# A change to a kernel

A Trainium2 kernel in raw Bass. Each change is traced through the code before it is run; then its result is given, and at the end why.

## The inputs

From the reference program:

~~~python
D_MODEL = 1024
BATCH = 1
SEQ = 512
DEPTH = 2
DA_HEADS = 8
DA_HEAD_DIM = 64
DA_WIDTH = DA_HEADS * 2 * DA_HEAD_DIM
SSD_WIDTH = D_MODEL
SSD_HEAD_DIM = 64
SSD_HEADS = SSD_WIDTH // SSD_HEAD_DIM
SSD_GROUPS = 2
SSD_STATE = 128
SSD_CONV = 4
SSD_CHUNK = 128
SSD_CONV_DIM = SSD_WIDTH + 2 * SSD_GROUPS * SSD_STATE
SW_HEADS = 16
SW_KV_HEADS = 2
SW_GQ = SW_HEADS // SW_KV_HEADS
SW_HEAD_DIM = 64
SW_WIDTH = SW_HEADS * SW_HEAD_DIM
SW_KV_WIDTH = SW_KV_HEADS * SW_HEAD_DIM
WINDOW = 128
Q_BLOCK = 128
EPS = 1e-5
N_EVEN = (DEPTH + 1) // 2
N_ODD = DEPTH // 2
EVEN_IN = 4 * DA_WIDTH + SSD_WIDTH + SSD_CONV_DIM + SSD_HEADS
EVEN_SPLITS = [DA_WIDTH, 2 * DA_WIDTH, 3 * DA_WIDTH, 4 * DA_WIDTH,
               4 * DA_WIDTH + SSD_WIDTH, 4 * DA_WIDTH + SSD_WIDTH + SSD_CONV_DIM]
ODD_IN = 2 * SW_WIDTH + 2 * SW_KV_WIDTH
ODD_SPLITS = [SW_WIDTH, SW_WIDTH + SW_KV_WIDTH, SW_WIDTH + 2 * SW_KV_WIDTH]
DEPTH_2 = 1
HEAD_DIM = 64
SB_HEADS = 4
DSA_HEADS = 4
NSA_HEADS = 4
def setup_inputs(seed=0):
    out = dict(first_inputs(seed))
    for name, value in second_inputs(seed + 1).items():
        if name != "x":
            out[name + "_2"] = value
    return out
def setup_inputs(seed=0):
    import zlib
    import numpy as np
    out = dict(_drawn_inputs(seed))
    spreads = {}
    factors = {'conv_b_a': 2.788,
     'ssd_norm_a': 3.955,
     'lambda_q1_a': 8.0,
     'lambda_k1_a': 8.0,
     'lambda_k2_a': 2.8,
     'subln_a': 6.812,
     'norm_c': 7.126,
     'b_in_c': 4.336,
     'cmp_pos_k_2': 8.0,
     'cmp_pos_v_2': 3.475,
     'norm_mem_q_2': 8.0,
     'norm_mem_kv_2': 6.816,
     'sinks_c': 4.913,
     'norm_ffn_2': 8.0}
    for name, (base, spread) in spreads.items():
        noise = np.random.default_rng([zlib.crc32(name.encode()), seed]).standard_normal(out[name].shape)
        drawn = base * np.exp(spread * noise) if base else spread * noise
        out[name] = __import__('jax').numpy.asarray(drawn.astype(out[name].dtype))
    for name, factor in factors.items():
        out[name] = (out[name] * factor).astype(out[name].dtype)
    return out
~~~

## The kernel

This version passes the check below. Parts that the changes do not touch are left out, as marked.

~~~python
import math
from contextlib import ExitStack
import concourse.bass as bass
import numpy as np
from concourse import mybir
F32 = mybir.dt.float32
F32R = mybir.dt.float32r
ALU = mybir.AluOpType
ACT = mybir.ActivationFunctionType
AXX = mybir.AxisListType.X
P = 128
D = 1024
S = 512
NT = S // P
KD = D // P
# ... lines 16 to 23 left out
NFF = FF // P
N_CMP = 31
EPS_A = 1e-5
EPS_B = 1e-6
# ... lines 28 to 48 left out
for _n, _w in [("dt_bias", 16), ("a_log", 16), ("d_skip", 16), ("sinks", 16), ("lq1", 64), ("lk1", 64),
               ("lq2", 64), ("lk2", 64)]:
    ROWS[_n] = (_at, _w)
# ... lines 52 to 58 stand in the diff
for _n, _c in STAGES:
    START[_n] = _at
    _at += _c
N_UNITS = _at
def build(nc, w_dram, x_dram, mem_dram, const_dram, cols_dram, rows_dram, big_dram, out_dram):
    ctx = ExitStack()
    with ctx:
# ... lines 66 to 69 left out
        def at(name, shape, dtype, place):
            return nc.alloc_sbuf_tensor_at(name, shape, dtype, offset=base + 4 * place)
# ... lines 72 to 78 left out
        LINE = 512
# ... lines 80 to 82 left out
        H_PLACE, HL_PLACE = take(KD * S, LINE), take(KD * S, LINE)
        h_hi = at("h_hi", [P, KD, S], F32R, H_PLACE)
        h_lo = at("h_lo", [P, KD, S], F32R, HL_PLACE)
        ARENA = take(26624, LINE)
# ... lines 87 to 89 left out
        scr = sb("scr", [P, 4096], LINE)
# ... lines 91 to 96 left out
        ps = ctx.enter_context(nc.psum_tensor("ps", [P, 8, 512], F32))
# ... lines 98 to 111 left out
        def col(name, i=0, n=1):
            a = COLS[name][0] + i
            return cols[:, a:a + n]
# ... lines 115 to 117 left out
        def part(a, shape):
# ... lines 119 to 125 left out
        ident = const("ident")
        ss = small[:, 0:64]
        ms = small[:, 64:128]
        rs = small[:, 128:192]
        neg_half = small[:, 192:256]
# ... lines 131 to 135 left out
        hi_ready, lo_ready = lasting_sem("hi_ready"), lasting_sem("lo_ready")
        weights_used = lasting_sem("weights_used")
# ... lines 138 to 148 left out
        last_read = {}
        def cut_high(act, u):
            act.wait_ge(raw_loaded[u % RAW], 16 * (u // RAW + 1))
            if u in last_read:
                act.wait_ge(*last_read[u])
            elif u - CUT >= first_unit[0]:
                act.wait_ge(weights_used, u - CUT + 1)
            act.activation(cut_hi[:, u % CUT, :], raw[:, u % RAW, :], ACT.Copy).then_inc(hi_ready, 1)
# ... lines 157 to 160 left out
        def unit(pe, u):
            pe.wait_ge(lo_ready, u + 1)
            return cut_hi[:, u % CUT, :], cut_lo[:, u % CUT, :]
        def product(pe, out, left, right, start, stop):
            a = pe.matmul(out, left[0], right[0], start=start, stop=False)
            pe.matmul(out, left[0], right[1], start=False, stop=False)
            return a, pe.matmul(out, left[1], right[0], start=False, stop=stop)
# ... lines 168 to 205 left out
        class Part:
            cuts = 0
# ... lines 208 to 211 left out
            def pe(self, pe):
                pass
            def act(self, act):
                pass
            def dve(self, dve):
                pass
            def pool(self, pool):
                pass
# ... lines 220 to 231 left out
            def act(self, act):
                act.dma_start(consts[:, 0:P], const_dram[:, 0:P]).then_inc(const_loaded, 16)
                act.dma_start(cols[:, :], cols_dram).then_inc(small_loaded, 16)
                act.dma_start(rows[:, :], rows_dram.partition_broadcast(P)).then_inc(small_loaded, 16)
            def pe(self, pe):
                pe.wait_ge(const_loaded, 16)
            def dve(self, dve):
                dve.memset(neg_half, -0.5).then_inc(setup_chain, 1)
            def pool(self, pool):
                pool.wait_ge(setup_chain, 1)
        class Lambda(Part):
            def act(self, act):
                act.wait_ge(lam_dots, 2)
                act.activation(small[:, 334:336], small[:, 332:334], ACT.Exp).then_inc(lam_exps, 1)
                act.activation(small[:, 336:352], row("a_log"), ACT.Exp).then_inc(lam_exps, 1)
                act.wait_ge(tables_loaded, 16)
# ... lines 248 to 264 left out
            def pe(self, pe):
                pe.wait_ge(tables_loaded, 16)
        class Norm(Part):
# ... lines 268 to 276 left out
            def act(self, act):
                for t in range(self.nt):
                    if self.ready:
                        act.wait_ge(*self.ready(t))
                    act.activation(self.xs[:, t, :], self.src[:, t, :], ACT.Square, scale=D ** -0.5,
                                   accum_out=ss[:, t:t + 1])\
# ... lines 283 to 289 left out
                for k in range(KD):
                    act.wait_ge(self.turned, k + 1)
                    act.activation(h_hi[:, k, 0:self.n_tok], ps[:, k, 0:self.n_tok], ACT.Copy,
                                   scale=col(self.gain, k)).then_inc(self.out_hi, 1)
            def add_eps(self, dve, t):
                dve.wait_ge(self.squared, t + 1)
                dve.tensor_scalar(ms[:, t:t + 1], ss[:, t:t + 1], self.eps, None, ALU.add).then_inc(self.mean, 1)
            def scale(self, dve, t):
                dve.wait_ge(self.rooted, t + 1)
                dve.tensor_scalar(self.xs[:, t, :], self.src[:, t, :], rs[:, t:t + 1], None, ALU.mult)\
                   .then_inc(self.scaled, 1)
# ... lines 301 to 305 left out
            def dve(self, dve):
# ... lines 307 to 318 left out
                for k in range(KD):
                    dve.wait_ge(self.out_hi, k + 1)
                    dve.scalar_tensor_tensor(h_lo[:, k, 0:self.n_tok], ps[:, k, 0:self.n_tok], col(self.gain, k),
                                             h_hi[:, k, 0:self.n_tok].bitcast(F32), ALU.mult, ALU.subtract)\
                       .then_inc(self.out_lo, 1)
            def pool(self, pool):
                for t in range(self.nt):
                    pool.wait_ge(self.mean, t + 1)
                    pool.tensor_tensor(rs[:, t:t + 1], ms[:, t:t + 1], neg_half[:, 0:1], ALU.pow)\
                        .then_inc(self.rooted, 1)
            def pe(self, pe):
                if self.after:
                    pe.wait_ge(*self.after.banks_read())
                for t in range(self.nt):
                    pe.wait_ge(self.scaled, t + 1)
                    for k in range(KD):
                        last = pe.transpose(ps[:, k, t * P:(t + 1) * P], self.xs[:, t, k * P:(k + 1) * P], ident)
                        if t == self.nt - 1:
                            last.then_inc(self.turned, 1)
        class Projection(Part):
            def __init__(self, tag, stage, jobs, outs, nt=NT, banks=(0, 1, 2, 3, 4, 5, 6, 7), norm=None, low="dve", beside=None):
                self.done, self.out_act, self.out_dve = sem(tag + "_done"), sem(tag + "_out_act"), sem(tag + "_out_dve")
                self.u0, self.jobs, self.outs, self.nt, self.banks = START[stage], jobs, outs, nt, banks
                self.n = self.cuts = dict(STAGES)[stage]
                self.pe_turns, self.span = KD * len(jobs), None
                self.starts = []
                for j, job in enumerate(jobs):
# ... lines 346 to 352 stand in the diff
                    for _ in range(1 if job[0] == "F" else nt):
                        self.widths.append(nt * P if job[0] == "F" else job[1])
                        self.last_unit.append(u - 1)
                assert u == self.n and len(self.widths) == len(outs), (tag, u, self.n)
            def bank(self, i, n):
                return ps[:, self.banks[i % len(self.banks)], 0:n]
            def all_read(self, pe):
                for who, done in (("act", self.out_act), ("dve", self.out_dve)):
                    n = sum(o[0] == who for o in self.outs)
                    if n:
                        pe.wait_ge(done, n)
            def emptied(self, pe, i):
                n_banks = len(self.banks)
                j = max((j for j in range(i) if self.banks[j % n_banks] == self.banks[i % n_banks]), default=-1)
                if j >= 0:
                    who = self.outs[j][0]
                    n = sum(o[0] == who for o in self.outs[:j + 1])
                    pe.wait_ge(self.out_act if who == "act" else self.out_dve, n)
            def pe(self, pe):
                u, i, n_tok = self.u0, 0, self.nt * P
                for job in self.jobs:
                    if job[0] == "F":
                        self.emptied(pe, i)
                        w = unit(pe, u)
                        for k in range(KD):
                            if self.norm and i == 0:
                                pe.wait_ge(self.norm.out_lo, k + 1)
                            a, z = product(pe, self.bank(i, n_tok), [v[:, k * P:(k + 1) * P] for v in w],
                                           (h_hi[:, k, 0:n_tok], h_lo[:, k, 0:n_tok]), k == 0, k == KD - 1)
                            if k == 0 and u:
                                a.then_inc(weights_used, 1)
                            if k < KD - 1:
                                yield
                        z.then_inc(self.done, 1)
# ... lines 387 to 393 left out
                    for k in range(KD):
                        if k % bk == 0:
                            w = unit(pe, u)
                        for t in range(self.nt):
                            a, z = product(pe, self.bank(i + t, n),
                                           (h_hi[:, k, t * P:(t + 1) * P], h_lo[:, k, t * P:(t + 1) * P]),
                                           [v[:, (k % bk) * n:(k % bk + 1) * n] for v in w], k == 0, k == KD - 1)
                            if k % bk == 0 and t == 0 and u:
                                a.then_inc(weights_used, 1)
                            if k == KD - 1:
                                z.then_inc(self.done, 1)
                        if k % bk == bk - 1:
                            u += 1
                        yield
# ... lines 408 to 414 stand in the diff
                            continue
                        act.wait_ge(self.done, i + 1)
                        bank = self.bank(i, self.widths[i])
                        if what == "copy":
                            act.activation(dst, bank, ACT.Copy, scale=arg).then_inc(self.out_act, 1)
                        elif what == "silu":
# ... lines 421 to 426 stand in the diff
            def dve(self, dve):
                for f in range(self.n + 1):
                    if self.low == "dve" and f < self.n:
                        cut_low(dve, self.u0 + f + 1)
                    for i, (who, what, dst, arg) in enumerate(self.outs):
                        if who != "dve" or self.last_unit[i] != f - 1:
                            continue
                        dve.wait_ge(self.done, i + 1)
# ... lines 435 to 454 left out
            def pool(self, pool):
                if self.low == "pool":
                    for f in range(1, self.n + 1):
                        cut_low(pool, self.u0 + f)
# ... lines 459 to 467 left out
            def act(self, act):
                for k in range(1, self.nk):
                    cut_high(act, self.u0 + k)
# ... lines 471 to 513 left out
            def pe(self, pe):
                for k in range(self.nk):
                    for t in range(NT):
                        last = pe.transpose(ps[:, k, t * P:(t + 1) * P], self.src(t, k), ident)
                    last.then_inc(self.turned, 1)
# ... lines 519 to 545 left out
            def pool(self, pool):
                for k in range(self.nk if self.gate else 0):
                    pool.wait_ge(self.out_hi, k + 1)
                    pool.tensor_tensor(self.dst(k)[1], self.gate(k), self.dst(k)[0].bitcast(F32),
                                       ALU.subtract).then_inc(self.out_lo, 1)
# ... lines 551 to 556 left out
            def pe(self, pe):
                if self.by_dve is None:
                    self.projection.all_read(pe)
                else:
                    pe.wait_ge(self.projection.out_dve, self.by_dve)
# ... lines 562 to 564 left out
            def pe(self, pe):
                pe.wait_ge(*self.attention.outputs)
        def attend(tag, units, maps=1, fill=None, squares=None, lead=None):
# ... lines 568 to 578 left out
            def pe_turns(step):
# ... lines 580 to 586 left out
            scored, maxed, expd, mixed, turned, pT_out, valued, out_done, dve_chain, esunk, squared = (
                sem(tag + "_" + m) for m in names)
# ... lines 589 to 599 left out
            NMAX, DEN, RDEN, ESINK, RATIO = 300, 308, 316, 324, 354
            class Attention(Part):
                cuts = fills
                squares_done = squared, n
                def pool(self, pool):
                    if lead:
                        lead.pool(pool, fill)
                    elif fill:
                        fill.pool(pool)
# ... lines 609 to 643 left out
                def act(self, act):
# ... lines 645 to 647 left out
                    for step in range(n + (LAG + 2 if squares else 2)):
                        for _ in range(turns(step)):
                            next(filler, None)
                        if step < n:
# ... lines 652 to 656 left out
                            for m in range(maps):
                                whole = u["mask"] is None
                                last = act.activation(prob(i, m), score(i, m) if whole else prob(i, m), ACT.Exp,
                                                      bias=stat(NMAX, i, m), scale=1.0 if whole else -1.0,
                                                      accum_out=stat(DEN, i, m))
# ... lines 662 to 741 left out
        def attend_pairs(tag, units, width, fill=None, lead=None, rest=None):
# ... lines 743 to 758 left out
                sem(tag + "_" + m) for m in names)
# ... lines 760 to 771 left out
            NMAX, DEN, RDEN, ESINK = 300, 308, 316, 324
# ... lines 773 to 775 left out
                def pool(self, pool):
                    if lead:
                        lead.pool(pool, fill)
                    elif fill:
                        fill.pool(pool)
# ... lines 781 to 938 left out
        for tok, what in ((v_tok, "copy"), (z_tok, "silu")):
# ... lines 940 to 953 left out
        units = []
# ... lines 955 to 991 left out
        gates = GateFill()
# ... lines 993 to 1003 left out
            def pe(self, pe):
                for t in range(NT):
                    last = pe.transpose(ps[:, 0, t * 16:(t + 1) * 16], dt_T[0:16, t * P:(t + 1) * P],
                                        ident[0:16, 0:16])
                last.then_inc(dt_turned, 1)
                gates.pe_turns(pe, 16)
# ... lines 1010 to 1020 left out
            def pool(self, pool):
                cut_low(pool, fill_g.u0 + 1)
# ... lines 1023 to 1140 left out
            def pool(self, pool):
                cut_low(pool, fill_g.u0 + 2)
                pool.wait_ge(*turn_out(6))
                pool.wait_ge(*turn_out(7))
                times_dt(pool, NT - 1, xdt_pool)
                cut_low(pool, fill_g.u0 + 3)
                root_heads(pool)
# ... lines 1148 to 1475 left out
        HALVES = (slice(0, 64), slice(64, 128))
# ... lines 1477 to 1515 left out
            def act(self, act):
                act.wait_ge(values_turned, 1)
                act.activation(v_tok, ps[:, 7, :].rearrange("p (t d) -> p t d", t=NT), ACT.Copy)
            def pe(self, pe):
                pe.wait_ge(norm_c.out_lo, 8)
                pe.wait_ge(in_c.out_dve, 2)
                for t in range(NT):
                    last = pe.transpose(ps[:, 7, t * P:(t + 1) * P], v_once[:, t * P:(t + 1) * P], ident)
                last.then_inc(values_turned, 1)
                pe.wait_ge(keys_c, 96)
# ... lines 1526 to 1528 left out
        units = []
# ... lines 1530 to 1543 left out
        fill_c.span = len(units) + 2
# ... lines 1545 to 1557 left out
            def act(self, act):
                for t in range(NT):
                    act.wait_ge(*self.before.ready(t))
                    act.activation(scr[:, t * D:(t + 1) * D], x[:, t, :], ACT.Square, scale=D ** -0.5,
                                   accum_out=ss[:, 32 + t:33 + t])\
                       .then_inc(self.squared, 1)
            def pool(self, pool):
                for t in range(NT):
                    pool.wait_ge(self.mean, t + 1)
                    pool.tensor_tensor(rs[:, 32 + t:33 + t], ms[:, 32 + t:33 + t], neg_half[:, 0:1], ALU.pow)\
                        .then_inc(self.rooted, 1)
            def scale(self, dve, t):
                dve.wait_ge(self.rooted, t + 1)
                dve.scalar_tensor_tensor(x[:, t, :], x[:, t, :], rs[:, 32 + t:33 + t], big_row[:, :],
                                         ALU.mult, ALU.mult).then_inc(self.scaled, 1)
            def add_eps(self, dve, t):
                dve.wait_ge(self.squared, t + 1)
                dve.tensor_scalar(ms[:, 32 + t:33 + t], ss[:, 32 + t:33 + t], self.eps, None, ALU.add)\
                   .then_inc(self.mean, 1)
# ... lines 1577 to 1583 left out
            def dve(self, dve):
                self.add_eps(dve, NT - 1)
                self.scale(dve, NT - 1)
# ... lines 1587 to 1617 left out
            def pool(self, pool):
                for t in range(NT):
                    pool.wait_ge(self.both, t + 1)
                    pool.tensor_tensor(rs[:, t:t + 1], ms[:, t:t + 1], neg_half[:, 0:1], ALU.pow)\
                        .then_inc(self.rooted, 1)
                pool.wait_ge(self.mean, 1)
                pool.tensor_tensor(rs[:, 32:36], ms[:, 32:36], neg_half[:, 0:4], ALU.pow).then_inc(self.root_x, 1)
# ... lines 1625 to 1631 left out
            def scale(self, dve, t):
                dve.wait_ge(self.rooted, t + 1)
                dve.tensor_scalar(self.xs[:, t, :], self.xs[:, t, :], rs[:, t:t + 1], None, ALU.mult)\
                   .then_inc(self.scaled, 1)
# ... lines 1636 to 1663 left out
        ft = part(0, [15, S])
        tv = part(7680, [NT, 512])
        gm = part(9728, [24, S])
# ... lines 1667 to 1677 left out
        class Mixer(Part):
# ... lines 1679 to 1683 left out
            def scale(self, j):
                return 0.125 if TILES[j] in (0, 1, 4, 5, 11, 12) else 1.0
# ... lines 1686 to 1755 left out
            def turn(self, dve, j):
# ... lines 1757 to 1802 left out
        fill_m2 = Projection("in_m2", "in_m2", [("F",)] * 10,
# ... lines 1804 to 1816 left out
        class StickBreaking(Part):
            cuts = fill_m2.n
            def pool(self, pool):
                fill_m2.pool(pool)
# ... lines 1821 to 1906 left out
            def dve(self, dve):
                filler = fill_m2.dve(dve)
                def softplus(h):
# ... lines 1910 to 1918 left out
                    for b in range(NT):
                        dve.wait_ge(sb_hi, 4 * h + b + 1)
                        dve.tensor_tensor(spl(spl_lo, h, b, b), nab[:, b, b * P:S], spl(spl_hi, h, b, b).bitcast(F32),
                                          ALU.subtract).then_inc(sb_sp, 1)
# ... lines 1923 to 1938 left out
                for _ in filler:
                    pass
        sel = arena[:, 25088:26624]
        sel_at = (None, 0, 256, 640)
# ... lines 1943 to 1969 stand in the diff
                                   col("pos", half * 16, 16).unsqueeze(2).broadcast_to([P, 16, N_CMP]),
                                   ALU.add).then_inc(cm_blocks, 1)
        mem_x = part(5632, [2, D])
        mem_loaded = sem("mem_loaded")
        class Selection:
            span = 17
            costs = [w + 187 if r < P // 8 else w // 4 for w in (256, 384, 512) for r in range(P // 8 + 1)]
            def rounds(self, step):
                share = sum(self.costs) * min(step, self.span) // self.span
                return sum(sum(self.costs[:r + 1]) <= share for r in range(len(self.costs)))
# ... lines 1980 to 1987 stand in the diff
                    for h in range(4):
                        i = 4 * (t - 1) + h
                        hp = (h % 2) * 64
                        if i >= 6:
                            pe.wait_ge(ix_relu, i - 5)
                        elif i == 5:
                            pe.wait_ge(sb_out, 16)
                        pe.matmul(ps[:, i % 6, 0:w], ft[hp:hp + 64, 2 + h // 2, t * P:(t + 1) * P],
                                  ft[hp:hp + 64, 7, 0:w], start=True, stop=True).then_inc(ix_scored, 1)
# ... lines 1997 to 2000 left out
            def act(self, act, filler):
                act.wait_ge(norm_m.x_out, NT)
                act.dma_start(big_row[:, :], big_dram[1, :].partition_broadcast(P)).then_inc(big_loaded, 16)
                act.dma_start(mem_x, mem_dram.rearrange("(t p) d -> p t d", p=P)).then_inc(mem_loaded, 16)
# ... lines 2005 to 2011 left out
                for t in range(NT):
                    act.activation(tv[:, t, 452:464], tv[:, t, 452:464], ACT.Tanh, scale=0.5).then_inc(gates_done, 1)
                for j in range(10):
                    act.activation(gm[:, j, :], gm[:, j, :], ACT.Tanh, scale=0.5).then_inc(gate_m2, 1)
# ... lines 2016 to 2048 left out
        units = []
        for j, (kt, vo) in enumerate(((8, 320), (9, 384))):
            for t in range(NT):
                w = (t + 1) * P
                for h in (0, 2):
                    units.append(dict(q=[token(ft[r, 4 + h // 2, :], t) for r in HALVES],
                                      k=[ft[r, kt, 0:w] for r in HALVES], w=w,
                                      mask=const("causal")[:, S - w:S], slope=[1.0, 1.0],
# ... lines 2057 to 2142 stand in the diff
                units.append(dict(q=[token(ft[r, h // 2, :], t) for r in HALVES], k=[ft[r, 6, 0:w] for r in HALVES],
                                  w=w, mask=selected(t) if t else const("causal")[:, S - w:S], slope=[1.0, 1.0],
                                  v=[[tv[:, b, 256:320]] * 2 for b in range(t + 1)],
# ... lines 2146 to 2152 stand in the diff
            sem(m) for m in cs_names)
        cs_flat, cs_turned_p = scr[:, 0:512], scr[:, 512:1024]
        cs_p = cs_flat.rearrange("p (i n) -> p i n", n=32)
        cs_p4 = cs_flat.rearrange("p (t h n) -> p t h n", t=NT, h=4)
        cs_max, cs_den = small[:, 816:832], small[:, 832:848]
        def per_row(a):
# ... lines 2159 to 2166 stand in the diff
            [("act", "copy", mem_kT[:, 0, :], 1.0), ("dve", "copy", mem_kT[:, 1, :], 1.0),
             ("act", "copy", mem_v[:, 0, :], 1.0), ("dve", "copy", mem_v[:, 1, :], 1.0)], nt=2, banks=(0, 1, 5, 6),
            norm=norm_kv)
        class CompressedKeys(Part):
            cuts = fill_kv.n
            def pe(self, pe):
                filler = fill_kv.pe(pe)
# ... lines 2174 to 2188 stand in the diff
                for t in range(NT):
                    last = pe.transpose(ps[:, 4, t * P:(t + 1) * P], cs_flat[:, t * P:(t + 1) * P], ident)
# ... lines 2191 to 2197 stand in the diff
                    if t % 2:
                        last.then_inc(cs_valued, 1)
# ... lines 2200 to 2218 stand in the diff
                    links[0] += 1
                    ins.then_inc(cs_chain, 1)
                    dve.wait_ge(cs_chain, links[0])
# ... lines 2222 to 2233 stand in the diff
                link(dve.tensor_scalar(cs_den, cs_den, 1e-30, None, ALU.max))
                link(dve.reciprocal(cs_den, cs_den))
                gate = tv[:, :, 452:464].rearrange("p t (h g) -> p t h g", g=3)[:, :, :, 0]
# ... lines 2237 to 2244 stand in the diff
                for i in range(2):
                    dve.wait_ge(cs_valued, i + 1)
                    dve.tensor_tensor(o_abc[:, 2 * i:2 * i + 2, 512:768], ps[:, 2 + i, :].rearrange("p (t d) -> p t d", t=2),
# ... lines 2248 to 2255 stand in the diff
        turn_o = Turn("om", lambda t, k: o_abc[:, t, k * P:(k + 1) * P],
                      lambda k: (o_parts[0][:, k, :], o_parts[1][:, k, :]), 6)
        up_done, up_gated, up_added, up_last, merged_hi, merged_lo = (
            sem(m) for m in ("up_done", "up_gated", "up_added", "up_last", "merged_hi", "merged_lo"))
        m_sum = scr[:, 0:4096].rearrange("p (j s) -> p j s", j=8)
        m_new = part(6144, [4, S])
        class Up(Part):
            cuts, nk = 6, 8
            u0 = START["up"]
            out_lo = merged_lo
            def wait_bank(self, pe, b):
                pe.wait_ge(up_gated, 17 + b)
            def pe(self, pe):
                pe.wait_ge(turn_o.out_lo, 6)
                for i in range(24):
# ... lines 2271 to 2275 left out
                    for k in range(2):
# ... lines 2277 to 2279 left out
                        if j + k == 0:
                            a.then_inc(weights_used, 1)
# ... lines 2282 to 2313 left out
            def low(self, dve, j):
# ... lines 2315 to 2330 left out
        up = Up()
# ... lines 2332 to 2339 left out
        fill_q.span, fill_q.starts = 3, (0, KD - 1)
        units = []
# ... lines 2342 to 2359 left out
        class FeedForward(Part):
            done, silu, prod, hi, lo = (sem(m) for m in ("ff_done", "ff_silu", "ff_prod", "ff_hi", "ff_lo"))
            cuts = 2 * NFF
# ... lines 2363 to 2403 left out
        class GatedUnits:
            nk, out_lo = NFF, FeedForward.lo
# ... lines 2406 to 2445 left out
def kernel(**inputs):
# ... lines 2447 to 2450 left out
    def feature(w):
        for j in range(w.shape[1] // P):
            stream.append(w[:, j * P:(j + 1) * P].reshape(KD, P, P).transpose(1, 0, 2).reshape(P, UNIT))
# ... lines 2454 to 2477 left out
    names = ["q_a", 256, "k_a", 256, "v_a", 256, "q_b", 256, "k_b", 64, "v_b", 64, "q_idx", 256, "k_idx", 64,
             "w_idx", 4, "q_c", 256, "k_cmp", 64, "v_cmp", 64, "k_sel", 64, "v_sel", 64, "k_win", 64, "v_win", 64,
             "g_c", 12, "g_merge", 3072]
    p, at = {}, 0
    for name, n in zip(names[::2], names[1::2]):
        p[name] = w[:, at:at + n]
        at += n
    feature(np.concatenate([p["q_b"], p["q_idx"], p["q_c"], p["k_b"], p["k_idx"], p["k_sel"], p["k_win"],
# ... lines 2486 to 2495 stand in the diff
    for half in range(2):
# ... lines 2497 to 2500 left out
    feature(a["w_mem_q_2"][0])
# ... lines 2502 to 2534 left out
~~~

## The check

Each version is built for the chip and then run in the instruction-level simulator with its race detector on. The run must end, and the outputs must be finite and agree with the reference within bounds. A version can fail by a data race, a semaphore race, a deadlock, NaN or inf, wrong values, a read of memory that it has not written, or a refusal by the build. The simulator fills memory that was never written with NaN and refuses most reads of bytes that still belong to an earlier tile. The race detector takes semaphore waits and drains, with what follows from them, as order. Queue order serves between TensorE's matmuls and transposes, except in the row-tile case below; on another engine it does not order a compute instruction's write after an earlier compute instruction's read, whatever the distance. It also counts as data races, when nothing orders them, two engines on one PSUM bank and 32-partition quadrant, reads included; two matmuls from different row tiles of one tiling mode into one bank and quadrant; and two Pool instructions in which different Q7 cores both read or both write the same 16 partitions, the cores being counted from each operand's start partition. A wait on an engine's compute instruction covers its earlier compute instructions. Most reads of SBUF or PSUM bytes last written under another tensor's name are refused, padding included.

## Change 1, to the kernel above

~~~diff
--- before.py
+++ after.py
@@ -52,7 +52,7 @@
     _at += _w
 N_ROWS = _at
 STAGES = [("in_a", 33), ("in_a2", 12), ("in_a3", 8), ("out_a", 16), ("in_c", 10), ("in_c2", 8), ("out_c", 8), ("in_m", 17),
-          ("in_m2", 10), ("in_m3", 14), ("cmp", 4), ("mem_kv", 4), ("up", 6),
+          ("in_m2", 10), ("in_m3a", 3), ("cmp", 4), ("in_m3b", 11), ("mem_kv", 4), ("up", 6),
           ("out_m", 8), ("mem_q", 1), ("mem_q2", 1), ("mem_out", 2), ("ffn_in", 2 * NFF), ("ffn_out", NFF)]
 START = {}
 _at = 0
@@ -346,7 +346,7 @@
                     bk = KD if job[0] == "F" else job[2]
                     self.starts += range(KD * j, KD * (j + 1), bk)
                 self.norm, self.low, self.beside = norm, low, beside
-                self.widths, self.last_unit = [], []
+                self.widths, self.last_unit, self.out_first = [], [], False
                 u = 0
                 for job in jobs:
                     u += 1 if job[0] == "F" else KD // job[2]
@@ -408,7 +408,7 @@
                     i += self.nt
             def act(self, act):
                 for f in range(self.n + 1):
-                    if f < self.n:
+                    if f < self.n and not self.out_first:
                         cut_high(act, self.u0 + f + 1)
                     for i, (who, what, dst, arg) in enumerate(self.outs):
                         if who != "act" or self.last_unit[i] != f - 1:
@@ -421,6 +421,8 @@
                             act.activation(dst, bank, ACT.Silu).then_inc(self.out_act, 1)
                         elif what == "tanh":
                             act.activation(dst, bank, ACT.Tanh, scale=arg).then_inc(self.out_act, 1)
+                    if f < self.n and self.out_first:
+                        cut_high(act, self.u0 + f + 1)
                     if self.beside:
                         self.beside.later_act(act, f)
                     yield
@@ -1943,27 +1945,33 @@
         relu_at = ((), (0, 256, 512, 768), (1024, 1408, 1792, 2176), (2560, 3072, 3584, 0))
         ix_scored, ix_relu, ix_sum, ix_top, ix_sel, gate_m2 = (
             sem(m) for m in ("ix_scored", "ix_relu", "ix_sum", "ix_top", "ix_sel", "gate_m2"))
-        fill_m3 = Projection("in_m3", "in_m3", [("F",)] * 14,
-                             [("act", "tanh", gm[:, 10 + j, :], 0.5) for j in range(14)], banks=(6, 7), low="pool")
+        fill_m3a = Projection("in_m3a", "in_m3a", [("F",)] * 3,
+                              [("act", "tanh", gm[:, 10 + j, :], 0.5) for j in range(3)], banks=(6, 7), low="pool")
+        fill_m3b = Projection("in_m3b", "in_m3b", [("F",)] * 11,
+                              [("act", "tanh", gm[:, 13 + j, :], 0.5) for j in range(11)],
+                              banks=(6, 6, 7, 6, 7, 6, 7, 6, 7, 6, 7), low="pool")
+        fill_m3b.out_first = True
         def selected(t):
             return sel[:, sel_at[t]:sel_at[t] + (t + 1) * P]
         def relu_of(t, h):
             return scr[:, relu_at[t][h]:relu_at[t][h] + (t + 1) * P]
         blocks = part(1024, [32, 32])
-        block_hi = at("block_hi", [P, 32, 32], F32R, H_PLACE)
-        block_lo = at("block_lo", [P, 32, 32], F32R, HL_PLACE)
+        block_hi = at("block_hi", [P, 32, 64], F32R, ARENA + 17920)
+        block_lo = at("block_lo", [P, 32, 64], F32R, ARENA + 19968)
         hid_k = small[:, 848:880]
         hid_v4 = small[:, 400:528]
         kc_T = small[:, 528:560]
         vc_diag = small[:, 560:816]
-        gelued = at("gelued", [32, 256], F32, H_PLACE + 2048)[:, :]
+        gelued = at("gelued", [64, P], F32, ARENA + 1024)[:, :]
         cm_zero, cm_diag, cm_blocks, cm_hi, cm_lo, cm_hid, cm_gelu, cm_turned, cm_hidden, cm_two, cm_out = (
             sem(m) for m in ("cm_zero", "cm_diag", "cm_blocks", "cm_hi", "cm_lo", "cm_hid", "cm_gelu", "cm_turned",
                              "cm_hidden", "cm_two", "cm_out"))
         def make_blocks(pool):
             pool.wait_ge(ix_scored, 12)
             pool.memset(blocks, 0.0).then_inc(cm_zero, 1)
-            pool.wait_ge(cm_zero, 1)
+            for half in (block_hi, block_lo):
+                pool.memset(half[:, :, :].bitcast(F32), 0.0).then_inc(cm_zero, 1)
+            pool.wait_ge(cm_zero, 3)
             src = ft[:, 10, :].rearrange("p (n j) -> p j n", j=16)
             for half in range(2):
                 pool.tensor_tensor(blocks[:, half * 16:half * 16 + 16, 0:N_CMP], src[:, :, half:half + N_CMP],
@@ -1980,8 +1988,10 @@
             def pool(self, pool, fill):
                 for f in range(1, fill.n + 1):
                     cut_low(pool, fill.u0 + f)
-                    if f == 7:
+                    if f == 1:
                         make_blocks(pool)
+                    if f == 15:
+                        norm_kv.roots(pool)
             def pe(self, pe, filler):
                 for t in range(1, NT):
                     w = (t + 1) * P
@@ -2057,86 +2067,99 @@
                                       v=[[tv[:, b, vo:vo + 64]] * 2 for b in range(t + 1)],
                                       out=o_abc[:, t, 512 + h * 64:512 + (h + 2) * 64],
                                       gate=tv[:, t, 453 + j + 3 * h:457 + j + 3 * h:3], add=j == 1))
-        class Compression(Part):
-            n = cuts = 4
-            pe_turns = 32
-            u0 = START["cmp"]
+        class GatesAndBlocks(Part):
+            n = cuts = fill_m3a.n + 4 + fill_m3b.n
+            u0, u_cmp = fill_m3a.u0, START["cmp"]
+            pe_turns, span = KD * (fill_m3a.n + fill_m3b.n + 1), 26
+            plan = {8: "gates a", 16: "gates a", 18: "blocks high", 20: "blocks low", 24: "gates a, cut 1", 28: "cut 2",
+                    32: "cut 3", 36: "cut 4", 42: "gelu", 46: "hidden", 52: "out",
+                    84: "square 0", 92: "square 1", 100: "eps", 108: "scale 0", 116: "scale 1"}
+            plan.update({KD * (fill_m3a.n + 2 + f): "gates b" for f in range(1, fill_m3b.n)})
+            steps = sorted(plan)
+            starts = tuple(f - KD for f in steps)
             def pe(self, pe):
-                pe.wait_ge(cm_lo, 1)
+                yield from fill_m3a.pe(pe)
+                pe.wait_ge(fill_m3a.out_act, 2)
+                pe.wait_ge(cm_lo, 2)
                 for q in range(4):
-                    w = unit(pe, self.u0 + q)
+                    w = unit(pe, self.u_cmp + q)
                     for l in range(8):
-                        for j in range(2):
-                            rows_j = slice(j * 64, j * 64 + 64)
-                            a, z = product(pe, ps[0:32, 6 + j, 0:P],
-                                           (block_hi[rows_j, q * 8 + l, :], block_lo[rows_j, q * 8 + l, :]),
-                                           [v[rows_j, l * P:(l + 1) * P] for v in w], q + l == 0, q * 8 + l == 31)
-                            if l + j == 0:
-                                a.then_inc(weights_used, 1)
+                        a, z = product(pe, ps[0:64, 7, 0:P], (block_hi[:, q * 8 + l, :], block_lo[:, q * 8 + l, :]),
+                                       [v[:, l * P:(l + 1) * P] for v in w], q + l == 0, q * 8 + l == 31)
+                        if l == 0:
+                            a.then_inc(weights_used, 1)
                         if q * 8 + l == 31:
                             z.then_inc(cm_hid, 1)
-                        yield
-                pe.wait_ge(cm_gelu, 2)
-                for j in range(2):
-                    pe.transpose(ps[:, 6 + j, P:P + 32], gelued[:, j * P:(j + 1) * P], ident[0:32, 0:32])\
-                      .then_inc(cm_turned, 1)
-                pe.wait_ge(cm_hidden, 2)
-                pe.matmul(ps[:, 6, 0:32], col("w2", 0, P), hid_k, start=True, stop=True)
-                pe.matmul(ps[:, 7, 0:64], hid_v4, col("w2", P, 64), start=True, stop=True).then_inc(cm_two, 1)
+                        if l % 2:
+                            yield
+                pe.wait_ge(fill_m3a.out_act, 3)
+                gate_turns = fill_m3b.pe(pe)
+                for turn in range(KD * fill_m3b.n):
+                    if turn == 6:
+                        pe.wait_ge(cm_gelu, 1)
+                        pe.transpose(ps[:, 7, 256:320], gelued, ident[0:64, 0:64]).then_inc(cm_turned, 1)
+                    if turn == 12:
+                        pe.wait_ge(cm_hidden, 2)
+                        pe.matmul(ps[:, 7, 0:32], col("w2", 0, P), hid_k, start=True, stop=True)
+                        pe.matmul(ps[:, 7, 32:96], hid_v4, col("w2", P, 64), start=True, stop=True).then_inc(cm_two, 1)
+                    if turn == 2 * KD:
+                        pe.wait_ge(cm_out, 5)
+                    next(gate_turns)
+                    yield
             def act(self, act):
-                act.wait_ge(fill_m3.done, fill_m3.n)
-                act.wait_ge(cm_blocks, 2)
-                act.activation(block_hi[:, :, :], blocks, ACT.Copy).then_inc(cm_hi, 1)
+                gates_a, gates_b = fill_m3a.act(act), fill_m3b.act(act)
+                next(gates_a)
                 yield
-                yield
-                for q in range(1, 5):
-                    cut_high(act, self.u0 + q)
+                for f in self.steps:
+                    what = self.plan[f]
+                    if what.startswith("gates a"):
+                        next(gates_a)
+                    elif what == "gates b":
+                        next(gates_b)
+                    elif what == "blocks high":
+                        act.wait_ge(cm_blocks, 2)
+                        for j, r in enumerate(HALVES):
+                            act.activation(block_hi[r, :, 32 * j:32 * j + 32], blocks[r, :, :], ACT.Copy).then_inc(cm_hi, 1)
+                    elif what == "gelu":
+                        act.wait_ge(cm_hid, 1)
+                        act.activation(gelued, ps[0:64, 7, 0:P], ACT.Gelu_apprx_tanh).then_inc(cm_gelu, 1)
+                        next(gates_b)
+                    elif what.startswith("square"):
+                        norm_kv.square(act, int(what[-1]))
+                    if "cut" in what:
+                        cut_high(act, self.u_cmp + int(what[-1]))
                     yield
-                act.wait_ge(cm_hid, 1)
-                for j in range(2):
-                    act.activation(gelued[:, j * P:(j + 1) * P], ps[0:32, 6 + j, 0:P], ACT.Gelu_apprx_tanh)\
-                       .then_inc(cm_gelu, 1)
+                for _ in gates_b:
+                    pass
             def dve(self, dve):
                 dve.memset(vc_diag, 0.0).then_inc(cm_diag, 1)
                 yield
-                dve.wait_ge(cm_hi, 1)
-                dve.tensor_tensor(block_lo[:, :, :], blocks, block_hi[:, :, :].bitcast(F32), ALU.subtract)\
-                   .then_inc(cm_lo, 1)
-                for _ in range(5):
+                for f in self.steps:
+                    what = self.plan[f]
+                    if what == "blocks low":
+                        for j, r in enumerate(HALVES):
+                            dve.wait_ge(cm_hi, j + 1)
+                            dve.tensor_tensor(block_lo[r, :, 32 * j:32 * j + 32], blocks[r, :, :],
+                                              block_hi[r, :, 32 * j:32 * j + 32].bitcast(F32), ALU.subtract)\
+                               .then_inc(cm_lo, 1)
+                    elif what == "hidden":
+                        dve.wait_ge(cm_turned, 1)
+                        dve.tensor_copy(hid_k, ps[:, 7, 256:288]).then_inc(cm_hidden, 1)
+                        dve.tensor_copy(hid_v4.rearrange("p (h n) -> p h n", h=4),
+                                        ps[:, 7, 288:320].unsqueeze(1).broadcast_to([P, 4, 32])).then_inc(cm_hidden, 1)
+                    elif what == "out":
+                        dve.wait_ge(cm_two, 1)
+                        dve.tensor_copy(kc_T, ps[:, 7, 0:32]).then_inc(cm_out, 1)
+                        dve.wait_ge(cm_diag, 1)
+                        for h in range(4):
+                            rows_h = slice(32 * h, 32 * h + 32)
+                            dve.tensor_copy(vc_diag[rows_h, h * 64:(h + 1) * 64], ps[rows_h, 7, 32:96]).then_inc(cm_out, 1)
+                    elif what == "eps":
+                        for t in range(2):
+                            norm_kv.add_eps(dve, t)
+                    elif what.startswith("scale"):
+                        norm_kv.scale(dve, int(what[-1]))
                     yield
-                dve.wait_ge(cm_turned, 2)
-                dve.tensor_copy(hid_k, ps[:, 6, P:P + 32]).then_inc(cm_hidden, 1)
-                dve.tensor_copy(hid_v4.rearrange("p (h n) -> p h n", h=4),
-                                ps[:, 7, P:P + 32].unsqueeze(1).broadcast_to([P, 4, 32])).then_inc(cm_hidden, 1)
-                dve.wait_ge(cm_two, 1)
-                dve.tensor_copy(kc_T, ps[:, 6, 0:32]).then_inc(cm_out, 1)
-                dve.wait_ge(cm_diag, 1)
-                for h in range(4):
-                    rows_h = slice(32 * h, 32 * h + 32)
-                    dve.tensor_copy(vc_diag[rows_h, h * 64:(h + 1) * 64], ps[rows_h, 7, 0:64]).then_inc(cm_out, 1)
-        class GatesThenBlocks(Part):
-            n = cuts = fill_m3.n + Compression.n
-            u0, blocks, rest = fill_m3.u0, Compression(), 12
-            pe_turns, span = KD * (fill_m3.n - 1) + rest + Compression.pe_turns, None
-            starts = (*range(0, KD * (fill_m3.n - 1), KD), KD * (fill_m3.n - 1) + 2,
-                      KD * fill_m3.n, *range(KD * (fill_m3.n - 1) + rest, KD * (fill_m3.n - 1) + rest + Compression.pe_turns, KD))
-            def pe(self, pe):
-                yield from fill_m3.pe(pe)
-                for _ in range(self.rest):
-                    yield
-                yield from self.blocks.pe(pe)
-            def act(self, act):
-                gate_turns = fill_m3.act(act)
-                for _ in range(fill_m3.n):
-                    next(gate_turns)
-                    yield
-                for _ in gate_turns:
-                    pass
-                yield from self.blocks.act(act)
-            def dve(self, dve):
-                for _ in range(fill_m3.n):
-                    yield
-                yield from self.blocks.dve(dve)
         for t in range(NT):
             w = (t + 1) * P
             for h in (0, 2):
@@ -2146,7 +2169,7 @@
                                   out=o_abc[:, t, 256 + h * 64:256 + (h + 2) * 64]))
                 if t:
                     units[-1]["mask_ready"] = (ix_sel, t)
-        other_attentions = attend_pairs("swa", units, S, fill=GatesThenBlocks(), lead=Selection())
+        other_attentions = attend_pairs("swa", units, S, fill=GatesAndBlocks(), lead=Selection())
         cs_names = ["cs_scored", "cs_chain", "cs_shifted", "cs_exp", "cs_prob", "cs_turned", "cs_pT", "cs_valued",
                     "cs_out"]
         cs_scored, cs_chain, cs_shifted, cs_exp, cs_prob, cs_turned, cs_pT, cs_valued, cs_out = (
@@ -2159,8 +2182,40 @@
             return a.unsqueeze(2).broadcast_to([P, 16, 32])
         def per_tile(name):
             return const(name).rearrange("p (t n) -> p t n", t=NT).unsqueeze(2).broadcast_to([P, NT, 4, 32])
-        norm_kv = Norm("norm_kv", mem_x, 2, EPS_B, "norm_mem_kv", scr[:, 1024:3072].rearrange("p (t d) -> p t d", t=2),
-                       lambda t: (mem_loaded, 16))
+        class MemoryNorm(Norm):
+            def square(self, act, t):
+                act.wait_ge(mem_loaded, 16)
+                act.wait_ge(cm_turned, 1)
+                if t:
+                    act.wait_ge(self.squared, t)
+                act.activation(part(1024, [1, D])[:, 0, :], mem_x[:, t, :], ACT.Square, scale=D ** -0.5,
+                               accum_out=ss[:, t:t + 1]).then_inc(self.squared, 1)
+            def roots(self, pool):
+                for t in range(2):
+                    pool.wait_ge(self.mean, t + 1)
+                    pool.tensor_tensor(rs[:, t:t + 1], ms[:, t:t + 1], neg_half[:, 0:1], ALU.pow).then_inc(self.rooted, 1)
+            def pe(self, pe):
+                pe.wait_ge(self.scaled, 2)
+                for k in range(KD):
+                    if k == 5:
+                        pe.wait_ge(*other_attentions.outputs)
+                    if k == 6:
+                        pe.wait_ge(cs_shifted, 1)
+                    for t in range(2):
+                        last = pe.transpose(ps[:, k, t * P:(t + 1) * P], self.xs[:, t, k * P:(k + 1) * P], ident)
+                    last.then_inc(self.turned, 1)
+            def act(self, act):
+                for k in range(KD):
+                    act.wait_ge(self.turned, k + 1)
+                    act.activation(h_hi[:, k, 0:self.n_tok], ps[:, k, 0:self.n_tok], ACT.Copy,
+                                   scale=col(self.gain, k)).then_inc(self.out_hi, 1)
+            def dve(self, dve):
+                for k in range(KD):
+                    dve.wait_ge(self.out_hi, k + 1)
+                    dve.scalar_tensor_tensor(h_lo[:, k, 0:self.n_tok], ps[:, k, 0:self.n_tok], col(self.gain, k),
+                                             h_hi[:, k, 0:self.n_tok].bitcast(F32), ALU.mult, ALU.subtract)\
+                       .then_inc(self.out_lo, 1)
+        norm_kv = MemoryNorm("norm_kv", mem_x, 2, EPS_B, "norm_mem_kv", mem_x)
         mem_kT, mem_v = part(25088, [2, 256]), part(25600, [2, 256])
         fill_kv = Projection(
             "mem_kv", "mem_kv", [("F",)] * 2 + [("T", 256, 4)],
@@ -2174,15 +2229,14 @@
                 def fill_unit():
                     for _ in range(KD):
                         next(filler)
-                pe.wait_ge(cm_out, 1)
+                pe.wait_ge(fill_m3b.out_act, fill_m3b.n)
                 for i in range(16):
                     t, h = i // 4, i % 4
                     hp = (h % 2) * 64
                     at_s = (2 * t + h // 2) * 32
-                    last = pe.matmul(ps[:, h % 2, at_s:at_s + 32], ft[hp:hp + 64, 4 + h // 2, t * P:(t + 1) * P],
+                    last = pe.matmul(ps[:, 6 + h % 2, at_s:at_s + 32], ft[hp:hp + 64, 4 + h // 2, t * P:(t + 1) * P],
                                      kc_T[hp:hp + 64, :], start=True, stop=True)
                 last.then_inc(cs_scored, 1)
-                pe.wait_ge(cs_shifted, 1)
                 norm_kv.pe(pe)
                 fill_unit()
                 pe.wait_ge(cs_prob, 1)
@@ -2191,7 +2245,6 @@
                 last.then_inc(cs_turned, 1)
                 fill_unit()
                 pe.wait_ge(cs_pT, 1)
-                pe.wait_ge(cm_out, 5)
                 for t in range(NT):
                     last = pe.matmul(ps[:, 2 + t // 2, t % 2 * 256:(t % 2 + 1) * 256],
                                      cs_turned_p[:, t * P:(t + 1) * P], vc_diag, start=True, stop=True)
@@ -2200,19 +2253,15 @@
                 for _ in filler:
                     pass
             def act(self, act):
-                norm, filler = norm_kv.act(act), fill_kv.act(act)
-                next(norm)
+                filler = fill_kv.act(act)
                 act.wait_ge(cs_shifted, 1)
                 act.activation(cs_flat, cs_flat, ACT.Exp).then_inc(cs_exp, 1)
                 next(filler)
-                for _ in norm:
-                    pass
+                norm_kv.act(act)
                 act.wait_ge(cs_turned, 1)
                 act.activation(cs_turned_p, ps[:, 4, :], ACT.Copy).then_inc(cs_pT, 1)
                 for _ in filler:
                     pass
-            def pool(self, pool):
-                norm_kv.pool(pool)
             def dve(self, dve):
                 links = [0]
                 def link(ins):
@@ -2222,12 +2271,10 @@
                 dve.wait_ge(cs_scored, 1)
                 for odd in range(2):
                     link(dve.tensor_tensor(cs_p4[:, :, odd::2, :],
-                                           ps[:, odd, 0:256].rearrange("p (t h n) -> p t h n", t=NT, h=2),
+                                           ps[:, 6 + odd, 0:256].rearrange("p (t h n) -> p t h n", t=NT, h=2),
                                            per_tile("cmp_neg")[:, :, 0:2, :], ALU.add))
                 link(dve.tensor_reduce(cs_max, cs_p, AXX, ALU.max))
                 dve.tensor_tensor(cs_p, cs_p, per_row(cs_max), ALU.subtract).then_inc(cs_shifted, 1)
-                norm = norm_kv.dve(dve)
-                next(norm)
                 dve.wait_ge(cs_exp, 1)
                 link(dve.tensor_tensor(cs_p4, cs_p4, per_tile("cmp01"), ALU.mult))
                 link(dve.tensor_reduce(cs_den, cs_p, AXX, ALU.add))
@@ -2237,8 +2284,7 @@
                 den4 = cs_den.rearrange("p (t h) -> p t h", t=NT)
                 link(dve.tensor_tensor(den4, den4, gate, ALU.mult))
                 dve.tensor_tensor(cs_p, cs_p, per_row(cs_den), ALU.mult).then_inc(cs_prob, 1)
-                for _ in norm:
-                    pass
+                norm_kv.dve(dve)
                 filler = fill_kv.dve(dve)
                 next(filler)
                 next(filler)
@@ -2248,8 +2294,8 @@
                                       o_abc[:, 2 * i:2 * i + 2, 512:768], ALU.add).then_inc(cs_out, 1)
                 for _ in filler:
                     pass
-        last_read[START["in_m3"] + 1] = fill_m2.done, fill_m2.n
-        last_read[START["mem_kv"] + 1] = cm_hid, 1
+        last_read[START["in_m3a"] + 1] = fill_m2.done, fill_m2.n
+        last_read[START["mem_kv"] + 1] = fill_m3b.done, fill_m3b.n
         run(StickBreaking(), other_attentions, CompressedKeys())
         o_parts = halves("o_abc", ARENA, ARENA + 3072, 6)
         recycle()
@@ -2486,10 +2532,11 @@
                             p["k_cmp"], p["v_cmp"], p["q_a"], p["k_a"]], 1))
     chunk(np.concatenate([p["v_a"], p["v_b"], p["v_sel"], p["v_win"], p["w_idx"], p["g_c"],
                           np.zeros((D, 48), np.float32)], 1), 512, 2)
-    feature(p["g_merge"])
+    feature(p["g_merge"][:, 0:13 * P])
     w1 = [a[n][0].reshape(4, 8, 64, P).transpose(0, 2, 1, 3).reshape(4, 64, UNIT) for n in ("cmp_w1_k_2", "cmp_w1_v_2")]
     for q in range(4):
         stream.append(np.concatenate([w1[0][q], w1[1][q]], 0))
+    feature(p["g_merge"][:, 13 * P:])
     kv = a["w_mem_kv_2"][0]
     feature(kv[:, 0:256])
     chunk(kv[:, 256:512], 256, 4)
~~~

### Trace

1. Hunks in order.
- STAGES: in_m3 (14) becomes in_m3a (3), cmp (4), in_m3b (11); mem_kv follows.
- Projection gets `out_first`, which puts outputs before `cut_high` in `act`.
- `fill_m3a` (banks 6, 7) and `fill_m3b` (banks 6,6,7,6,7,...). `block_hi`/`block_lo` become [P,32,64] at ARENA+17920 and +19968; `gelued` becomes [64,P] at ARENA+1024; two more memsets on `cm_zero`.
- `Selection.pool`: blocks at f == 1, `norm_kv.roots` at f == 15.
- `GatesAndBlocks` replaces `Compression` and `GatesThenBlocks`: bank 7, the `cm_*` semaphores.
- `MemoryNorm` works in place in `mem_x`.
- `CompressedKeys`: cs scores in banks 6 and 7, `pool` removed, norm turned into plain calls.
- `last_read` keys and targets; the host stream order.

2. Stream against STAGES. The host appends 13 feature units of `g_merge`, then four w1 units, then the other 11. `in_m2` takes 10 of the 13, in_m3a 3, cmp 4, in_m3b 11. Relative to u0 = START["in_m3a"], m3a is 0..2, cmp 3..6, m3b 7..17 and mem_kv 18... The orders agree.

3. Cuts on ACT. The first `next(gates_a)` cuts u0+1; steps 8 and 16 cut u0+2 and u0+3; step 24 runs f = 3 (output only) and then "cut 1" gives u0+4; steps 28, 32 and 36 give u0+5..7; "gelu" runs gates_b f = 0, giving u0+8; the ten "gates b" steps give u0+9..18. Each unit is cut once, in order. The final `for _ in gates_b` does output 10. Pool's f = 1..18 matches.

4. PE turns are 24 + 16 + 88 = 128, against `pe_turns` = 120. The old text also ran 8 over (112+12+32 = 156 against 148), and `starts` subtracts KD, consistent with the lead consuming 8 turns; those lines are left out. The new numbers keep that convention.

5. Do banks 6 and 7 collide? m3a outputs use 6, 7, 6. cmp in bank 7 follows `pe.wait_ge(fill_m3a.out_act, 2)`. m3b job 0 in bank 6 follows `out_act, 3`. Job 1 reuses bank 6 through `emptied`, which waits for output 0. ACT at step 48 emits that output before `cut_high(u0+9)`, whose wait needs job 1 to start; `out_first` removes that cycle. The transpose into 7[256:320] follows `cm_gelu`, the second-layer matmuls follow `cm_hidden` 2, and job 2 in bank 7 follows `cm_out, 5`. Closed.

6. Are the arena bytes free? `gm` starts at 9728, so 17920 is gm row 16 and 22016 is its end: the blocks cover rows 16..23. m3b writes row 16 as job 3, after `cm_hid` on PE. The memsets wait `ix_scored` 12, behind `sb_out` 16. `blocks` (1024..2048) is ft rows 2 and 3, whose index reads are over at `ix_scored` 12. `gelued` is written after `cm_hid`, which follows `cm_lo` 2, so both readers of `blocks` are done. The square's scratch waits `cm_turned`. No read crosses tensor names here.

7. Block-diagonal operand. Memsets give zeros, `cm_zero` 3 orders them, and partitions 0..63 fill columns 0..31 and 64..127 fill 32..63. The product has 64 rows: k hidden, then v hidden. After the transpose, 256:288 is k and 288:320 is v, as DVE reads them. Values agree. The memsets go through a F32 bitcast into a F32R operand; the Trainium skill does not say whether the build objects.

8. MemoryNorm data. ACT squares after `mem_loaded`; DVE adds eps after `squared`; Pool's pow follows `mean`; DVE scales in place after `rooted`. ACT's reads of `mem_x` are ordered before the overwrite through `squared`. `pe` waits `scaled, 2`. Banks 6 and 7 wait `cs_shifted`, after DVE's read of the scores. Bank 5 waits for the attention outputs. The attention's use of banks 0..4 is left out.

9. cs scores. hp = 0 goes only to bank 6 and hp = 64 only to bank 7, so row tiles do not share a bank. `kc_T` and `vc_diag` are covered by the earlier `cm_out, 5`.

10. Removed block: `CompressedKeys.pool`, which called `norm_kv.pool`. Formerly Pool did all `cut_low` up to f = 18 (mem_kv's unit 0), and then the pow that increments `rooted`. DVE's wait on `rooted` therefore covered Pool's increment of `lo_ready` for unit 18. Now the pow sits at f = 15 and cuts 16, 17 and 18 come after it. Is DVE's own `lo_ready` increment for unit 19 still ordered after Pool's for unit 18?

11. The two increments. Pool: `cut_low(pool, fill.u0 + 18)`. DVE: `fill_kv.dve` with the default `low="dve"`, first `next(filler)`, doing `cut_low(dve, mem_kv + 1)`. PE's wait for unit 18 is `pe.wait_ge(lo_ready, u + 1)`, a count either increment can complete.

12. Ordinary units are chained: `cut_high` of u waits `weights_used` ≥ u-CUT+1, so with CUT = 2 (suggested by `last_read` naming the +1 units) PE has started u-1 and so has waited for `lo_ready` u. Unit 19 is an exception: `last_read[START["mem_kv"] + 1] = fill_m3b.done, fill_m3b.n`. That says unit 17 is finished, which needs Pool's cut 17 but not 18. A larger CUT would look back further still.

13. Other paths from Pool's cut 18 to DVE's cut 19. DVE waits `cs_scored` (PE, after m3b outputs), `cs_exp` (ACT, after `cs_shifted`) and `out_hi` 1..8 (ACT, after `turned`). PE's `norm_kv.pe` issues all of `turned` before `fill_unit()` reaches `unit(pe, mem_kv)`, the only printed wait that needs cut 18. ACT's cut 19 comes before `norm_kv.act` and waits `raw_loaded` and `fill_m3b.done`. `rooted` covers only cuts up to 15. The body of `cut_low` is left out, but its four lines hold little beyond the `hi_ready` wait and the subtraction. No printed edge orders them.

14. Consequence. With Pool late on cut 18, DVE's increment for 19 would raise `lo_ready` to the value PE awaits for unit 18, and PE would read `cut_lo` before Pool wrote it. Pool will usually be early, so values would probably be right, but a detector that works from waits sees two increments from two engines that can meet one wait.

15. The other `last_read` entry, in_m3a + 1: Pool cuts that unit and, through `fill_m2.pool`, apparently the one before it, so both increments come from one engine. It closes.

16. Deadlock around the roots: Pool at f = 15 waits `mean` 2, from DVE step 100 after the squares at 84 and 92. Cut 16 is needed by PE at turn 24+16+72 = 112, later than step 100. It closes.

17. Forecast: buffers, banks and cut order hold. The fault met first is the lost ordering between Pool's and DVE's increments of `lo_ready` at mem_kv, a semaphore race. The remaining doubt is an ordering wait in unseen attention lines.

Verdict before the run: it fails with a semaphore race (chance of passing: 22 in 100).

### Result

The version failed with a semaphore race.

~~~text
SemaphoreRace: DVE (I-10924) increments semaphore 104:lo_ready from 141 to 142 and is not ordered after SP (I-8076)'s wait for it >= 141, which can be met by Pool (I-11007) (incremented it to 141) and also by this update: on hardware the wait may pass after either.
~~~

## Trying a fix

Steps 10 to 14 found it: unit 18 is START["mem_kv"] = 140, cut by Pool (140 to 141); DVE's cut of 141 makes 142. The reported waiter is SP, not PE. DVE must wait for `lo_ready` 141 before starting `fill_kv.dve`, which orders its increment after Pool's for every waiter.

~~~diff
--- before.py
+++ after.py
@@ -2286,4 +2286,5 @@
                 dve.tensor_tensor(cs_p, cs_p, per_row(cs_den), ALU.mult).then_inc(cs_prob, 1)
                 norm_kv.dve(dve)
+                dve.wait_ge(lo_ready, START["mem_kv"] + 1)
                 filler = fill_kv.dve(dve)
                 next(filler)
~~~

DVE's increment to 142 now follows all increments that make 141, so neither SP's nor PE's wait can be met by it instead. No cycle appears: ACT's cut of unit 140 precedes its part of `CompressedKeys`, and Pool's cut depends on nothing DVE does after the new wait. The later cuts of this stage are all DVE's. The remaining risk is a fault hidden so far, such as the attention's use of banks 0 to 4. Chance of passing: 84 in 100.

The patched version passed the check.

The run confirms that the DVE wait removes the reported race and adds no deadlock; the patched version was not run on a chip. That Pool's cut of unit 140 needs nothing from DVE after the new wait rests on the body of `cut_low`, which is left out; the pass agrees with it. The wait supplies the missing order between two incrementing engines, so it cures the fault and keeps the whole change. DVE can no longer start its cut of unit 141 while Pool still cuts unit 140. Directly before `norm_kv.dve(dve)` the wait would supply the same order.

## Why change 1 failed

The settled rule decides the case: an increment that a wait did not count is safe if it is ordered after the wait, or after the increments that the wait counted. Before the change, `rooted` gave the second order, because the pow followed Pool's last cut. The wait for `rooted` is printed in `Norm.scale`; the lines of `Norm.dve` that would call it are left out. A chip could be harmed: the overview page of the Trainium skill says that engines run in parallel and synchronize only through semaphores (not run).

The trace in hindsight. Steps 10 to 13 decided it: the moved pow, the two engines' increments and the missing edge. Steps 11 and 14 follow PE's wait, while the message names SP's wait for the same count; that line is left out. Step 12 guessed CUT = 2, and step 13 guessed what `cut_low` holds. The pass of the patched version settles, for the check, the doubts over the F32 bitcast memset of step 7, the turn convention of step 4 and the attention's banks of step 8.

To carry over. When a change moves or removes an instruction whose semaphore another engine awaits, check which earlier increments that wait also covered, above all where a shared counting semaphore passes from one incrementing engine to another.
